# A change to a kernel

A Trainium2 kernel in raw Bass. Each change is traced through the code before it is run; then its result is given, and at the end why.

## The inputs

From the reference program:

~~~python
D_MODEL = 2048
BATCH = 1
SEQ = 256
DEPTH = 2
N_HEADS = 16
HEAD_DIM = D_MODEL // N_HEADS
BRANCH = N_HEADS * HEAD_DIM
PLE_DIM = 256
ROPE_THETA = 10000.0
SB_Q_BLOCK = 128
MOBA_BLOCK = 256
MOBA_TOPK = 3
MOBA_Q_CHUNK = 64
N_A = DEPTH // 2
N_B = DEPTH - N_A
DEEPNORM_ALPHA = (2.0 * DEPTH) ** 0.25
DEEPNORM_BETA = (8.0 * DEPTH) ** -0.25
LN_EPS = 1e-5
NEG_BIG = -1e30
kernel_name = 'yoco_stickbreak_moba_hybrid'
_drawn_inputs = setup_inputs
def setup_inputs(seed: int = 0) -> dict:
    key = jax.random.key(seed)
    ks = jax.random.split(key, 13)
    f32 = jnp.float32
    def nrm(k, shape, scale):
        return jax.random.normal(k, shape, f32) * scale
    return {
        'x': nrm(ks[0], (BATCH, SEQ, D_MODEL), 1.0),
        'p': nrm(ks[1], (DEPTH, BATCH, SEQ, PLE_DIM), 1.0),
        'w_in_a': nrm(ks[2], (N_A, D_MODEL, 4 * BRANCH), D_MODEL ** -0.5),
        'w_out_a': nrm(ks[3], (N_A, BRANCH, D_MODEL), BRANCH ** -0.5 * DEEPNORM_BETA),
        'w_kv': nrm(ks[4], (D_MODEL, 2 * BRANCH), D_MODEL ** -0.5),
        'ln_kv_g': 1.0 + nrm(ks[5], (D_MODEL,), 0.02),
        'ln_kv_b': nrm(ks[6], (D_MODEL,), 0.02),
        'w_in_b': nrm(ks[7], (N_B, D_MODEL, 2 * BRANCH), D_MODEL ** -0.5),
        'w_out_b': nrm(ks[8], (N_B, BRANCH, D_MODEL), BRANCH ** -0.5 * DEEPNORM_BETA),
        'ln_g': 1.0 + nrm(ks[9], (DEPTH, D_MODEL), 0.02),
        'ln_b': nrm(ks[10], (DEPTH, D_MODEL), 0.02),
        'w_ple': nrm(ks[11], (DEPTH, PLE_DIM, D_MODEL), PLE_DIM ** -0.5),
        'w_ple_gate': nrm(ks[12], (DEPTH, D_MODEL, D_MODEL), D_MODEL ** -0.5),
    }
def setup_inputs(seed=0):
    import zlib
    import numpy as np
    out = dict(_drawn_inputs(seed))
    spreads = {}
    factors = {'ln_kv_g': 8.0, 'ln_kv_b': 8.0}
    for name, (base, spread) in spreads.items():
        noise = np.random.default_rng([zlib.crc32(name.encode()), seed]).standard_normal(out[name].shape)
        drawn = base * np.exp(spread * noise) if base else spread * noise
        out[name] = jnp.asarray(drawn.astype(out[name].dtype))
    for name, factor in factors.items():
        out[name] = (out[name] * factor).astype(out[name].dtype)
    return out
~~~

## The kernel

This version passes the check below. Parts that the changes do not touch are left out, as marked.

~~~python
import math
from contextlib import ExitStack
import concourse.bass as bass
import numpy as np
from concourse import mybir
F32 = mybir.dt.float32
F32R = mybir.dt.float32r
BF16 = mybir.dt.bfloat16
ALU = mybir.AluOpType
ACT = mybir.ActivationFunctionType
AX = mybir.AxisListType
P = 128
NEG = -1e30
LN_EPS = 1e-5
COLS = 512
PIECE_K = 2
# ... lines 17 to 19 left out
SQUARE = 32
MOVED = 16 * (P // SQUARE) ** 2
def build(nc, xt, x, pt, w_in_a, w_out_a, w_kv, w_in_b, w_out_b, w_ple, w_ple_gate,
          ln_rows, ln_cols, rope, out):
    D, T = xt.shape
    TT = T // P
    KT = D // P
    DH = P
    HG = COLS // DH
    G = D // COLS
    PC = KT // PIECE_K
    HALF = DH // 2
    LAYERS = w_ple.shape[0]
    ALPHA = (2.0 * LAYERS) ** 0.25
    SCALE = 1.0 / math.sqrt(DH)
    SC = 3 * P
    assert TT == 2 and PC == SPLITS and LAYERS == 2 and HG == 4 and G == 4
    N_QKVZ = 0
    N_OUT = [N_QKVZ + 4 * G * PC, 0]
    N_PLE = [N_OUT[0] + G * PC, 0]
    N_GATE = [N_PLE[0] + G, 0]
    N_Q = N_GATE[0] + G * PC
    N_Z = N_Q + G * PC
    N_KV = N_Z + G * PC
    N_OUT[1] = N_KV + 2 * G * PC
    N_PLE[1] = N_OUT[1] + G * PC
    N_GATE[1] = N_PLE[1] + G - 1
# ... lines 47 to 50 left out
    C_GATE = [C_OUT[0] + G, 0]
    C_Q = C_GATE[0] + G
    C_Z = C_Q + G
    C_KV = C_Z + G
# ... lines 55 to 59 left out
    S_X2 = PC + 2 * G
    S_KV = PC + 3 * G
# ... lines 62 to 65 left out
    with ExitStack() as ctx:
        def sb(name, shape, dt=F32):
            return ctx.enter_context(nc.sbuf_tensor(name, [P, *shape], dt))
        def sem(name):
            return ctx.enter_context(nc.semaphore(name))
# ... lines 71 to 73 left out
        act0 = sb("act0", [2, KT, T], F32R)
        act1 = sb("act1", [2, KT, T], F32R)
# ... lines 76 to 82 left out
        heads = sb("heads", [3 * HG * T + 2 * 2 * SC])
        v_or_z_at = nc.sbuf_base
        v_or_z = sb("v_or_z", [TT, COLS])
        v_parts = nc.alloc_sbuf_tensor_at("v_parts", [P, 2, COLS], F32R, offset=v_or_z_at)
        stage_at = nc.sbuf_base
        stage = sb("stage", [HG * T])
# ... lines 89 to 106 left out
        acc = ctx.enter_context(nc.psum_tensor("acc", [P, 4 * COLS], F32))
        aux = ctx.enter_context(nc.psum_tensor("aux", [P, 4 * COLS], F32))
        x2_spill = nc.dram_tensor("x2_spill", [T, D], F32).ap()
        tokens = "p (t n) -> p t n"
        qn, kn, vn_a, zn = (big0[:, i * TT * COLS:(i + 1) * TT * COLS] for i in range(4))
# ... lines 112 to 114 left out
        q_all = big0[:, :].rearrange("p (h t) -> p h t", t=T)
        sz_all = big1[:, :].rearrange("p (h t) -> p h t", t=T)
        x_raw = big1[:, :].rearrange("p (k t) -> p k t", t=T)
        res = [big1[:, :].rearrange(tokens, t=TT), big0[:, :].rearrange(tokens, t=TT)]
        ple = [big0[:, :].rearrange(tokens, t=TT), big1[:, :].rearrange(tokens, t=TT)]
        HT = HG * T
# ... lines 121 to 124 left out
        gain = heads[:, 0:D]
        offset = heads[:, D:2 * D]
        NS = P // SQUARE
        def squares(ap):
# ... lines 129 to 135 stand in the diff
        roped_rows = heads[:, 2 * HT:3 * HT].rearrange(tokens, t=TT)
        stage_kt = stage[:, :].rearrange("p (k t) -> p k t", t=T)
        stage_tn = stage[:, :].rearrange(tokens, t=TT)
        p_raw = stage[:, 0:PIECE_K * T].rearrange("p (k t) -> p k t", t=T)
# ... lines 140 to 146 left out
        aux_kt = [aux[:, 0:HT].rearrange("p (k t) -> p k t", t=T),
                  aux[:, HT:2 * HT].rearrange("p (k t) -> p k t", t=T)]
        def acc_of(parity):
            if isinstance(parity, int):
                return acc[:, parity * 2 * COLS:(parity + 1) * 2 * COLS].rearrange(tokens, t=TT)
            return acc[:, bass.ts(parity, 2 * COLS)].rearrange(tokens, t=TT)
        def quarter(ap, c):
            return ap[:, HG * c:HG * c + HG] if isinstance(c, int) else ap[:, bass.ds(c * HG, HG)]
        def columns(ap, c):
            return ap[:, :, COLS * c:COLS * c + COLS] if isinstance(c, int) else ap[:, :, bass.ts(c, COLS)]
# ... lines 157 to 176 left out
        q_group_ready = sem("pool_q_group_ready")
        masks_done = sem("act_masks_done")
        hi_ready = sem("act_hi_ready")
        act_hi = sem("act_operand_hi")
        p_hi = sem("act_p_hi")
        qT_ready = sem("act_qT_ready")
# ... lines 183 to 193 left out
        sz_ready = sem("act_sz_ready")
        ple_evac = sem("act_ple_evac")
        sig_ready = sem("act_sig_ready")
        normed_1 = sem("act_normed_1")
        lo_ready = sem("dve_lo_ready")
        act_ready = sem("dve_operand_ready")
        p_ready = sem("dve_p_ready")
        chunk_evac = sem("dve_chunk_evac")
# ... lines 202 to 212 left out
        roped = sem("dve_roped")
# ... lines 214 to 217 left out
        moments_done = sem("dve_moments_done")
        var_done = sem("dve_var_done")
# ... lines 220 to 230 stand in the diff
        p_kept = sem("act_p_kept")
        last_product = sem("dve_last_product")
        qT_psum = sem("pe_qT_psum")
        kT_psum = sem("pe_kT_psum")
        scores_ready = sem("pe_scores_ready")
        cum_ready = sem("pe_cum_ready")
        probsT_psum = sem("pe_probsT_psum")
        pv_done = sem("pe_pv_done")
        zT_psum = sem("pe_zT_psum")
        lnT_psum = sem("pe_lnT_psum")
        x2T_psum = sem("pe_x2T_psum")
        block = ctx.enter_context(nc.Block())
        @block.sync
        def _(sp):
            def load(n, r, matrix, j, c):
                rows = matrix[j * PIECE_K * P:(j + 1) * PIECE_K * P, :]
                cols = rows[:, c * COLS:(c + 1) * COLS] if isinstance(c, int) else rows[:, bass.ts(c, COLS)]
                if not isinstance(n, int) or n >= RAWS:
                    sp.wait_ge(lo_ready, n - RAWS + 1)
                sp.dma_start(raw[:, r % RAWS], cols.rearrange("(k p) n -> p k n", p=P)) \
                    .then_inc(w_landed[r % RAWS], 16)
            def load_chunk(n, base, matrix, c, after=None):
                for j in range(PC):
# ... lines 254 to 275 stand in the diff
                    rows = slice((j * PIECE_K + i) * P, (j * PIECE_K + i + 1) * P)
                    sp.dma_start(x_raw[:, PIECE_K * j + i], xt[rows, :]).then_inc(x_sem, 16)
                    sp.dma_start(raw[:, j, i], wa[rows, 0:COLS]).then_inc(w_sem, 16)
            for j in range(RAWS, PC):
                sp.dma_start(x_raw[:, PIECE_K * j:PIECE_K * (j + 1), :],
                             xt[j * PIECE_K * P:(j + 1) * PIECE_K * P, :].rearrange("(k p) t -> p k t", p=P)) \
                    .then_inc(x_landed[j], 16)
                load(j, j, wa, j, 0)
# ... lines 284 to 295 stand in the diff
                    load(n + i, (n + i) % SPLITS, w_out, j, c)
                    for step in after.get(i, ()):
# ... lines 298 to 309 stand in the diff
            load_out_ple_gate(1, w_out_b[0], {})
            load(N_LAST, N_LAST % SPLITS, w_ple[1], 0, G - 1)
            with sp.Fori(0, G - 1) as c:
                sp.wait_ge(x2_ready, c + (G + 1))
                sp.dma_start(out[:, bass.ts(c, COLS)].rearrange("(t p) n -> p t n", p=P),
                             columns(res[1], c)).then_inc(out_stored, 16)
            for i, (t, lo, hi) in enumerate(LAST_PARTS):
                sp.wait_ge(x2_ready, 2 * G + i)
# ... lines 318 to 321 left out
        def _(pool):
# ... lines 323 to 357 left out
            pool.wait_ge(act_ready, S_OUT[0] + G)
            load_ln_rows(0)
            inverse_std(0)
            with pool.Fori(0, G) as c:
                pool.wait_ge(x2_ready, c + 1)
                pool.dma_start(x2_spill[:, bass.ts(c, COLS)].rearrange("(t p) n -> p t n", p=P),
                               columns(res[0], c)).then_inc(x2_spilled, 16)
            inverse_std(1)
            with pool.Fori(0, G) as g:
                pool.wait_ge(qT_ready, g + (G + 1))
                pool.wait_ge(scores_ready, g * 2 + 2 * G)
                nc.gpsimd.tensor_copy(qT[:, :, 0:P], quarter(q_all, g)[:, :, 0:P]).then_inc(q_group_ready, 1)
            pool.wait_ge(q_group_ready, G)
            pool.wait_ge(q_lo, 2 * G)
            pool.wait_ge(x2_spilled, 16 * G)
# ... lines 373 to 375 left out
            pool.wait_ge(act_ready, S_OUT[1] + G)
# ... lines 377 to 379 left out
        def _(act):
            def split(n, r):
# ... lines 382 to 384 left out
                nc.scalar.activation(w_hi[:, r], raw[:, r % RAWS], ACT.Copy).then_inc(hi_ready, 1)
            def pieces(n, base, after=None, count=PC, before=None):
                for j in range(count):
                    for step in (before or {}).get(j, ()):
                        step()
                    if not isinstance(n, int) or n + j + SPLITS < PIECES:
                        split(n + (j + SPLITS), (base + j) % SPLITS)
                    for step in (after or {}).get(j, ()):
                        step()
# ... lines 394 to 401 stand in the diff
                nc.scalar.activation(by_square(q_parts[:, 0]), qT_x, ACT.Copy, scale=SCALE).then_inc(q_hi, 1)
            def k_copies(k):
                act.wait_ge(k_moved, k * MOVED + MOVED)
                nc.scalar.activation(by_square(k_own), kT_x[:, 1::TT], ACT.Copy).then_inc(kT_ready, 1)
                nc.scalar.activation(by_square(k_parts[:, 0]), kT_x[:, 0::TT], ACT.Copy).then_inc(k_hi, 1)
            def values_hi(k):
                act.wait_ge(piece_used, k * (4 * PC) + 3 * PC)
                nc.scalar.activation(v_parts[:, 0], acc_of(0)[:, 0], ACT.Copy).then_inc(v_hi, 1)
# ... lines 410 to 417 left out
            def queries_hi_b(k):
                nc.scalar.activation(q1_parts[:, 0], quarter(q_all, k - G)[:, :, P:T], ACT.Copy).then_inc(q_hi, 1)
# ... lines 420 to 423 left out
            def exp_abs(k, b):
# ... lines 425 to 427 left out
                nc.scalar.activation(prob[:, b], prob[:, b], ACT.Exp, scale=-1.0).then_inc(exp_done, 1)
# ... lines 429 to 432 left out
            def softplus_hi(k, b):
                act.wait_ge(sp_ready, k * 2 + (b + 1))
                nc.scalar.activation(sp_parts[:, 0, b], prob[:, b], ACT.Copy).then_inc(sp_hi, 1)
# ... lines 436 to 451 stand in the diff
                    for h in range(2):
                        lo, hi = (0, P) if t == 0 else (P, SC)
                        i = 2 * t + h
                        last = nc.scalar.activation(prob[:, b, h, lo:hi], aux_b[:, 2 * b + h, lo:hi], ACT.Exp,
                                                    bias=neg_max[:, b, i:i + 1],
                                                    accum_out=row_sum[:, b, i:i + 1])
                last.then_inc(probs_raw, 1)
# ... lines 459 to 472 left out
            for j in range(RAWS, PC):
                act.wait_ge(x_landed[j], 16)
                part = slice(PIECE_K * j, PIECE_K * (j + 1))
# ... lines 476 to 506 left out
            def ple_out(layer, c):
                act.wait_ge(piece_used, N_PLE[layer] + c + 1)
                src = (aux if c < 2 else acc)[:, (c % 2) * 2 * COLS:(c % 2 + 1) * 2 * COLS]
                nc.scalar.activation(columns(ple[layer], c), src.rearrange(tokens, t=TT), ACT.Copy) \
                    .then_inc(ple_evac, 1)
            def normalise(k, src, dst):
                act.wait_ge(shift_done, k + 1)
                nc.scalar.activation(dst[:, 1], src[:, 1], ACT.Identity, bias=shift[:, 1:2],
                                     scale=rstd[:, 1:2]).then_inc(normed_1, 1)
            def full_hi(k, c):
                act.wait_ge(full_ready, k + 1)
                operand_hi(act0, stage_kt, c)
            def sigmoid_gate(layer, c, parity):
                act.wait_ge(piece_used, c * PC + (N_GATE[layer] + PC))
# ... lines 521 to 531 stand in the diff
                nc.scalar.activation(p_last, p_act.bitcast(F32), ACT.Copy).then_inc(p_kept, 1)
            def out_ple_gate(layer, after_out):
                n = N_OUT[layer]
# ... lines 535 to 542 left out
                turns |= {1: full_step[2:3], 2: [keep_p]} if layer else {2: full_step[2:3]}
                pieces(n, n, count=G - layer, before=turns)
# ... lines 545 to 551 stand in the diff
                    for t in range(TT):
                        act.wait_ge(*((tile_0_done, LAYERS + 1) if t == 0 else (piece_used, N_LAST)))
                        act.wait_ge(x2_ready, 2 * G - 1)
                        nc.scalar.activation(stage_tn[:, t], acc_of((G - 1) % 2)[:, t], ACT.Sigmoid) \
                            .then_inc(sig_ready, 1)
            out_ple_gate(0, gate_group(G - 1))
            def ln_hi(c):
# ... lines 559 to 576 stand in the diff
            def after_k_b(k):
                return {0: [lambda: probsT_copies(k, 0)], 1: [lambda: probsT_copies(k, 1)],
                        4: [lambda: gated_hi(k, k - G)]}
            with act.Fori(0, G - 1) as g:
# ... lines 581 to 586 left out
        def _(dve):
# ... lines 588 to 591 left out
            def pieces(n, base, after=None, count=PC, before=None):
                for j in range(count):
                    for step in (before or {}).get(j, ()):
                        step()
                    if not isinstance(n, int) or n + j + SPLITS < PIECES:
                        split(n + (j + SPLITS), (base + j) % SPLITS)
                    for step in (after or {}).get(j, ()):
                        step()
            def operand_lo(s, dst, src, c):
                dve.wait_ge(act_hi, s + 1)
                nc.vector.tensor_tensor(quarter(dst[:, 1], c), src, quarter(dst[:, 0], c).bitcast(F32),
                                        ALU.subtract).then_inc(act_ready, 1)
            def evacuate(n_end, parity, dst):
                dve.wait_ge(piece_used, n_end)
# ... lines 606 to 614 stand in the diff
                                               op0=ALU.max, op1=ALU.add).then_inc(sp_raw, 1)
                dve.wait_ge(sp_raw, k * 2 + (b + 1))
                for h in range(2):
                    diagonal = prob[:, b, h].rearrange("p (s c) -> p s c", c=P)[:, 0:3:2]
                    last = nc.vector.tensor_tensor(diagonal, diagonal,
                                                   past[:, :].unsqueeze(1).broadcast_to((P, 2, P)), ALU.mult)
                last.then_inc(sp_ready, 1)
# ... lines 622 to 673 left out
            def chunk_end(n, parity, dst):
                return {PC - 1: [lambda: evacuate(n + PC, parity, dst)]}
# ... lines 676 to 724 left out
            def statistics(r, c):
                for t in range(TT):
                    s = stats[:, t, c, :] if isinstance(c, int) else stats[:, t, bass.ds(c, 1), :]
                    last = nc.vector.bn_stats(s, r[:, t])
                last.then_inc(stats_done, 1)
            def find_shift(k):
                dve.wait_ge(stats_done, G * (k + 1))
                for t in range(TT):
                    last = nc.vector.bn_aggr(moments[:, t], stats[:, t])
                last.then_inc(moments_done, 1)
                dve.wait_ge(moments_done, k + 1)
                nc.vector.tensor_scalar(var_eps[:, :], moments[:, :, 1], LN_EPS, None, ALU.add).then_inc(var_done, 1)
                dve.wait_ge(rstd_done, k + 1)
                nc.vector.scalar_tensor_tensor(out=shift[:, :], in0=moments[:, :, 0], scalar=-1.0, in1=rstd[:, :],
                                               op0=ALU.mult, op1=ALU.mult).then_inc(shift_done, 1)
                dve.wait_ge(shift_done, k + 1)
# ... lines 741 to 756 stand in the diff
                dve.wait_ge(p_hi, layer + 1)
                nc.vector.tensor_tensor(p_act[:, 1], p_raw, p_act[:, 0].bitcast(F32), ALU.subtract) \
                    .then_inc(p_ready, 1)
            def gain_and_offset(layer, c):
                e = c + layer * G
                x1 = columns(res[layer], c)
                cols = slice(c * COLS, (c + 1) * COLS) if isinstance(c, int) else bass.ts(c, COLS)
                row = lambda r: r[:, cols].unsqueeze(1).broadcast_to((P, TT, COLS))
                dve.wait_ge(ln_rows_landed, 32 * (layer + 1))
                dve.wait_ge(normed_1, 2 * layer * G + G)
# ... lines 767 to 773 stand in the diff
                dve.wait_ge(ple_evac, G * (layer + 1) - layer)
# ... lines 775 to 796 stand in the diff
                               if c < G - 1}
                       | {G * PC - 1: [lambda: add_last_residual(layer), lambda: find_shift(2 * layer)]
                          + [lambda r=r: normalise(r, r) for r in x1] + turned[0]})
# ... lines 800 to 810 stand in the diff
                    gain_and_offset(layer, c)
                    dve.wait_ge(x1_ready, 2 * G)
                    for i, (t, lo, hi) in enumerate(LAST_PARTS):
# ... lines 814 to 816 left out
                        nc.vector.tensor_tensor(gate, aux_b[:, i, lo:hi], gate, ALU.mult).then_inc(last_product, 1)
                        dve.wait_ge(last_product, i + 1)
                        nc.vector.tensor_tensor(r, r, gate, ALU.add).then_inc(x2_ready, 1)
            out_ple_gate(0, gate_steps(G - 1))
            def rotate(n_end, parity):
                dve.wait_ge(piece_used, n_end)
                src = acc_of(parity).rearrange("p t (h d) -> p t h d", d=DH)
                first, second = src[:, :, :, 0:HALF], src[:, :, :, HALF:DH]
# ... lines 825 to 827 left out
                nc.vector.tensor_tensor(rope_tmp[:, :, :, 0:HALF], second, sin, ALU.mult).then_inc(rope_mul, 1)
                nc.vector.tensor_tensor(rope_tmp[:, :, :, HALF:DH], first, sin, ALU.mult).then_inc(chunk_evac, 1)
            def rotate_end(k, c_evac):
                dve.wait_ge(rope_mul, k + 1)
                dve.wait_ge(chunk_evac, c_evac)
                nc.vector.tensor_tensor(roped_out[:, :, :, 0:HALF], roped_out[:, :, :, 0:HALF],
# ... lines 834 to 855 stand in the diff
            def row_max(k, b):
                dve.wait_ge(scores_ready, k * 2 + (b + 1))
                mask_scores(k, b, future)
                dve.wait_ge(masked, k * 2 + (b + 1))
                for t, (lo, hi) in enumerate(((0, P), (P, SC))):
                    last = nc.vector.tensor_reduce(out=neg_max[:, b, 2 * t:2 * t + 2],
                                                   in_=aux_b[:, 2 * b:2 * b + 2, lo:hi],
                                                   axis=AX.X, op=ALU.max, negate=True)
                last.then_inc(neg_max_ready, 1)
            def divide(k, b):
# ... lines 866 to 869 left out
                for t, (lo, hi) in enumerate(((0, P), (P, SC))):
                    part = prob[:, b, :, lo:hi]
                    last = nc.vector.tensor_tensor(
# ... lines 873 to 910 left out
        def _(pe):
# ... lines 912 to 931 left out
            def chunk(n, base, operand, parity, c, quarters=None, after=None, last=False):
                if not isinstance(c, int) or c >= 2:
                    pe.wait_ge(chunk_evac, c - 1)
                for j in range(PC):
                    halves = quarters == S_X and j < RAWS
                    if quarters == S_X:
                        if not halves:
                            pe.wait_ge(act_ready, j + 1)
                    elif quarters is not None and j % 2 == 0:
                        pe.wait_ge(act_ready, quarters + j // 2 + 1)
                    piece(n + j, (base + j) % SPLITS, operand, range(PIECE_K * j, PIECE_K * (j + 1)),
                          acc_of(parity), j == 0, j == PC - 1, by_token=last and j == PC - 1, halves=halves)
                    for step in (after or {}).get(j, ()):
                        step()
            def transposes(src, dst, signal):
                for i in range(HG):
                    for t in range(TT):
                        mm = nc.tensor.transpose(dst[:, i, t * P:(t + 1) * P], src[:, t, i * P:(i + 1) * P],
                                                 ident[:, :])
                mm.then_inc(signal, 1)
# ... lines 952 to 1012 left out
            chunk(c * PC, 0, act0, 0, c, after=after_v(G - 1, c))
            chunk((c + 1) * PC, 0, act0, 1, c + 1, after=after_z(G - 1, c + 1))
# ... lines 1015 to 1021 stand in the diff
                    if j == 0:
                        pe.wait_ge(chunk_evac, C_OUT[layer] + c - 1)
                    if c == 0 and j % 2 == 0:
                        pe.wait_ge(act_ready, S_OUT[layer] + j // 2 + 1)
# ... lines 1026 to 1029 left out
            def ple_and_gate(layer):
                k = 2 * G * layer
                s = S_GATE[layer]
                def turn(i):
# ... lines 1034 to 1050 left out
                n, c0 = N_GATE[layer], C_GATE[layer]
                pe.wait_ge(ple_evac, layer * G + G - 1)
                chunk(n, n, act0, 0, c0, quarters=s, after={1: [lambda: turn(3)]})
# ... lines 1054 to 1061 stand in the diff
                    last_ple_product()
            def last_ple_product():
                r = N_LAST % SPLITS
                pe.wait_ge(lo_ready, N_LAST + 1)
                pe.wait_ge(p_kept, 1)
                for bank, (t, lo, hi) in enumerate(LAST_PARTS):
                    for i in range(PIECE_K):
                        p_hi_t, p_lo_t = (p_last[:, s, i, t * P:(t + 1) * P] for s in range(2))
                        dst = aux_b[:, bank, lo:hi]
                        nc.tensor.matmul(dst, p_hi_t, w_hi[:, r, i, lo:hi], start=i == 0, stop=False)
# ... lines 1072 to 1098 stand in the diff
                transposes(roped_rows, aux_kt[1], kT_psum)
            def query_scores(k, b):
# ... lines 1101 to 1111 left out
            def probs_turn(k, b):
                pe.wait_ge(probs_ready, (k - G) * 2 + (b + 1))
                for i in range(2):
                    for s in range(3):
# ... lines 1116 to 1129 stand in the diff
            def after_k_b(k, v_chunk):
# ... lines 1131 to 1137 stand in the diff
                c = g * 2 + (C_KV + 1)
                chunk(n, N_KV, act0, 1, c, after=after_v_b(g + G))
                chunk(n + PC, N_KV, act0, 0, c + 1, after=after_k_b(g + G, c))
# ... lines 1141 to 1175 left out
~~~

## The check

Each version is built for the chip and then run in the instruction-level simulator with its race detector on. The run must end, and the outputs must be finite and agree with the reference within bounds. A version can fail by a data race, a semaphore race, a deadlock, NaN or inf, wrong values, a read of memory that it has not written, or a refusal by the build. The simulator fills memory that was never written with NaN and refuses most reads of bytes that still belong to an earlier tile.

## Change 1, to the kernel above

~~~diff
--- before.py
+++ after.py
@@ -129,7 +129,13 @@
             return ap.rearrange("p (a x c) -> p x a c", a=NS, c=SQUARE)
         def by_square(ap):
             return ap.rearrange("p h (t a c) -> p (h t) a c", a=NS, c=SQUARE)
-        kT_x, qT_x, gt_x = (squares(ap) for ap in (heads[:, 0:HT], heads[:, HT:2 * HT], heads[:, 2 * HT + 4 * SC:]))
+        def turned_rows(ap):
+            return ap.rearrange("p t (h b c) -> p t h b c", b=NS, c=SQUARE)
+        def turned_squares(ap):
+            return ap.rearrange("p (b h t c) -> p t h b c", b=NS, h=HG, t=TT)
+        vz_flat = v_or_z.rearrange("p t n -> p (t n)")
+        kT_flat, qT_flat, gt_flat = heads[:, 0:HT], heads[:, HT:2 * HT], heads[:, 2 * HT + 4 * SC:]
+        kT_x, qT_x, gt_x, stage_x = (squares(ap) for ap in (kT_flat, qT_flat, gt_flat, stage[:, :]))
         sz_a = zn.rearrange("p (h t) -> p h t", t=T)
         rope_tmp = heads[:, 0:HT].rearrange("p (t h d) -> p t h d", t=TT, d=DH)
         roped_out = heads[:, 2 * HT:3 * HT].rearrange("p (t h d) -> p t h d", t=TT, d=DH)
@@ -220,11 +226,15 @@
         shift_done = sem("dve_shift_done")
         normed_0 = sem("dve_normed_0")
         full_ready = sem("dve_full_ready")
-        x2_sum = sem("dve_x2_sum")
         x2_ready = sem("dve_x2_ready")
         q_moved = sem("dma_q_moved")
         k_moved = sem("dma_k_moved")
         z_moved = sem("dma_z_moved")
+        x2_moved = sem("dma_x2_moved")
+        ln_moved = sem("dma_ln_moved")
+        q_turned = sem("dve_q_turned")
+        x2_turned = sem("dve_x2_turned")
+        ln_turned = sem("dve_ln_turned")
         piece_used = sem("pe_piece_used")
         tile_0_done = sem("pe_tile_0_done")
         last_ple = sem("pe_last_ple")
@@ -254,22 +264,34 @@
                     load(n + j, (base + j) % SPLITS, matrix, j, c)
                     for step in (after or {}).get(j, ()):
                         step()
-            def exchange(turned, count, dst, src, moved, group):
-                if group == 0:
-                    sp.wait_ge(turned, count)
-                rows = slice(group * SQUARE, (group + 1) * SQUARE)
-                for g in range(NS):
-                    sp.dma_start(dst[g * SQUARE:(g + 1) * SQUARE, group * HT // NS:(group + 1) * HT // NS],
-                                 src[rows, g * HT // NS:(g + 1) * HT // NS]).then_inc(moved, 16)
-            def q_exchange(c, first=PC // 2 - 1):
-                return {first + i: [lambda i=i: exchange(chunk_evac, c + 1, heads[:, HT:2 * HT], qn, q_moved, i)]
-                        for i in range(NS)}
-            def k_exchange(c, first=PC // 2 - 1):
-                return {first + i: [lambda i=i: exchange(chunk_evac, c + 1, heads[:, 0:HT], kn, k_moved, i)]
-                        for i in range(NS)}
-            def z_exchange(c, first=PC // 2 - 1):
-                return {first + i: [lambda i=i: exchange(chunk_evac, c + 1, heads[:, 2 * HT + 4 * SC:], zn, z_moved, i)]
-                        for i in range(NS)}
+            def exchange(turned, count, dst, src, moved, at):
+                def group(i):
+                    if i == 0:
+                        sp.wait_ge(turned, count)
+                    rows = slice(i * SQUARE, (i + 1) * SQUARE)
+                    for g in range(NS):
+                        sp.dma_start(dst[g * SQUARE:(g + 1) * SQUARE, i * HT // NS:(i + 1) * HT // NS],
+                                     src[rows, g * HT // NS:(g + 1) * HT // NS]).then_inc(moved, 16)
+                return {j: [lambda i=i: group(i) for i in range(NS) if at[i] == j] for j in at}
+            SOON, LATE, MIDDLE = (3, 4, 5, 6), (5, 5, 6, 6), (1, 1, 2, 2)
+            def q_exchange_a(c):
+                return exchange(chunk_evac, c + 1, qT_flat, qn, q_moved, SOON)
+            def k_exchange_a(c):
+                return exchange(chunk_evac, c + 1, kT_flat, kn, k_moved, SOON)
+            def z_exchange_a(c, first=0):
+                return exchange(chunk_evac, c + 1, gt_flat, zn, z_moved, [first + j for j in SOON])
+            def x2_exchange(c):
+                return exchange(x2_turned, c + 1, stage[:, :], vz_flat, x2_moved, LATE)
+            def ln_exchange(c):
+                return exchange(ln_turned, c + 1, gt_flat, stage[:, :], ln_moved, MIDDLE)
+            def q_exchange(c):
+                return exchange(q_turned, c + 1, qT_flat, kT_flat, q_moved, LATE)
+            def z_exchange(c):
+                def silu_done():
+                    sp.wait_ge(sz_ready, c + G)
+                steps = exchange(chunk_evac, c + (C_Z + 1), gt_flat, vz_flat, z_moved, SOON)
+                steps[SOON[0]] = [silu_done] + steps[SOON[0]]
+                return steps
             wa = w_in_a[0]
             for j in range(RAWS):
                 for i, (x_sem, w_sem) in enumerate(((x_half_landed[j], w_half_landed[j]), (x_landed[j], w_landed[j]))):
@@ -284,12 +306,12 @@
             load_chunk(PC, 0, wa, G)
             with sp.Fori(0, G - 1) as g:
                 n = g * (4 * PC) + 2 * PC
-                load_chunk(n, 0, wa, g + 2 * G, q_exchange(g * 4))
-                load_chunk(n + PC, 0, wa, g + 3 * G, k_exchange(g * 4 + 1))
+                load_chunk(n, 0, wa, g + 2 * G, q_exchange_a(g * 4))
+                load_chunk(n + PC, 0, wa, g + 3 * G, k_exchange_a(g * 4 + 1))
                 load_chunk(n + 2 * PC, 0, wa, g + 1)
-                load_chunk(n + 3 * PC, 0, wa, g + 1 + G, z_exchange(g * 4 + 3))
-            load_chunk(N_OUT[0] - 2 * PC, 0, wa, 3 * G - 1, q_exchange(4 * G - 4))
-            load_chunk(N_OUT[0] - PC, 0, wa, 4 * G - 1, k_exchange(4 * G - 3))
+                load_chunk(n + 3 * PC, 0, wa, g + 1 + G, z_exchange_a(g * 4 + 3))
+            load_chunk(N_OUT[0] - 2 * PC, 0, wa, 3 * G - 1, q_exchange_a(4 * G - 4))
+            load_chunk(N_OUT[0] - PC, 0, wa, 4 * G - 1, k_exchange_a(4 * G - 3))
             def load_out_ple_gate(layer, w_out, after):
                 n = N_OUT[layer]
                 for i, (c, j) in enumerate(OUT_ORDER):
@@ -298,12 +320,25 @@
                         step()
                 for c in range(G - layer):
                     load(N_PLE[layer] + c, (N_PLE[layer] + c) % SPLITS, w_ple[layer], 0, c)
-                with sp.Fori(0, G) as c:
-                    load_chunk(c * PC + N_GATE[layer], N_GATE[layer], w_ple_gate[layer], c)
-            load_out_ple_gate(0, w_out_a[0], z_exchange(4 * G - 1, PC + PC // 2 - 1))
-            with sp.Fori(0, 2 * G) as c:
-                load_chunk(c * PC + N_Q, N_Q, w_in_b[0], c)
-            with sp.Fori(0, G) as g:
+                if layer:
+                    with sp.Fori(0, G) as c:
+                        load_chunk(c * PC + N_GATE[1], N_GATE[1], w_ple_gate[1], c)
+                else:
+                    with sp.Fori(0, 2) as c:
+                        load_chunk(c * PC + N_GATE[0], N_GATE[0], w_ple_gate[0], c)
+                    with sp.Fori(2, G) as c:
+                        load_chunk(c * PC + N_GATE[0], N_GATE[0], w_ple_gate[0], c, x2_exchange(c - 2))
+            load_out_ple_gate(0, w_out_a[0], z_exchange_a(4 * G - 1, PC))
+            wb = w_in_b[0]
+            load_chunk(N_Q, N_Q, wb, 0, x2_exchange(G - 2))
+            load_chunk(N_Q + PC, N_Q, wb, 1)
+            with sp.Fori(2, G + 2) as c:
+                load_chunk(c * PC + N_Q, N_Q, wb, c, ln_exchange(c - 2) | q_exchange(c - 2))
+            with sp.Fori(G + 2, 2 * G) as c:
+                load_chunk(c * PC + N_Q, N_Q, wb, c, z_exchange(c - (G + 2)))
+            load_chunk(N_KV, N_KV, w_kv, 0, z_exchange(G - 2))
+            load_chunk(N_KV + PC, N_KV, w_kv, G, z_exchange(G - 1))
+            with sp.Fori(1, G) as g:
                 n = g * (2 * PC) + N_KV
                 load_chunk(n, N_KV, w_kv, g)
                 load_chunk(n + PC, N_KV, w_kv, g + G)
@@ -394,8 +429,8 @@
             def operand_hi(dst, src, c):
                 nc.scalar.activation(quarter(dst[:, 0], c), src, ACT.Copy).then_inc(act_hi, 1)
             def copy_qT(k, dst):
-                act.wait_ge(qT_psum, k - (G - 1))
-                nc.scalar.activation(dst, aux_kt[0], ACT.Copy, scale=SCALE).then_inc(qT_ready, 1)
+                act.wait_ge(q_moved, k * MOVED + MOVED)
+                nc.scalar.activation(by_square(dst), qT_x, ACT.Copy, scale=SCALE).then_inc(qT_ready, 1)
             def q_copies(k):
                 act.wait_ge(q_moved, k * MOVED + MOVED)
                 nc.scalar.activation(by_square(q_scaled), qT_x, ACT.Copy, scale=SCALE).then_inc(qT_ready, 1)
@@ -436,16 +471,15 @@
             def stick_weights(k, b):
                 act.wait_ge(masked, k * 2 + (b + 1))
                 nc.scalar.activation(prob[:, b], scores_of(b), ACT.Exp).then_inc(w_ready, 1)
-            def silu_z(k, dst, src):
-                act.wait_ge(zT_psum, k - (G - 1))
-                nc.scalar.activation(dst, src, ACT.Silu).then_inc(sz_ready, 1)
+            def silu_z(k, dst):
+                act.wait_ge(z_moved, k * MOVED + MOVED)
+                nc.scalar.activation(by_square(dst), gt_x, ACT.Silu).then_inc(sz_ready, 1)
             def gated_hi(k, c):
                 act.wait_ge(gated, k + 1)
                 operand_hi(act1, gt, c)
             def silu_z_group(k):
                 act.wait_ge(act_ready, k + S_OUT[0])
-                act.wait_ge(z_moved, k * MOVED + MOVED)
-                nc.scalar.activation(by_square(sz_a), gt_x, ACT.Silu).then_inc(sz_ready, 1)
+                silu_z(k, sz_a)
             def softmax_exp(k, b):
                 act.wait_ge(neg_max_ready, (k - G) * 2 + (b + 1))
                 for t in range(TT):
@@ -521,11 +555,14 @@
                 if not isinstance(c, int) or c + layer > 0:
                     act.wait_ge(x2_ready, c + layer * G)
                 if layer == 0 and not isinstance(c, int):
-                    act.wait_ge(x2T_psum, c)
+                    act.wait_ge(act_ready, c + S_X2)
                 nc.scalar.activation(stage_tn, acc_of(parity), ACT.Sigmoid).then_inc(sig_ready, 1)
             def x2_hi(c):
-                act.wait_ge(x2T_psum, c + 1)
-                operand_hi(act1, aux_kt[0], c)
+                act.wait_ge(x2_moved, c * MOVED + MOVED)
+                nc.scalar.activation(by_square(quarter(act1[:, 0], c)), stage_x, ACT.Copy).then_inc(act_hi, 1)
+            def last_x2_hi():
+                act.wait_ge(x2T_psum, 1)
+                operand_hi(act1, aux_kt[0], G - 1)
             def keep_p():
                 act.wait_ge(p_ready, LAYERS)
                 act.wait_ge(piece_used, N_PLE[1])
@@ -545,7 +582,7 @@
                 n = N_GATE[layer]
                 pieces(n, n, {PC - 1: [lambda: sigmoid_gate(layer, 0, 0)]}, before={0: full_step[3:4]})
                 with act.Fori(1, G - layer) as c:
-                    pieces(c * PC + n, n, ({3: [lambda: x2_hi(c - 1)]} if layer == 0 else {})
+                    pieces(c * PC + n, n, ({6: [lambda: x2_hi(c - 1)]} if layer == 0 else {})
                            | {PC - 1: [lambda: sigmoid_gate(layer, c, c % 2)]})
                 if layer:
                     pieces(n + (G - 1) * PC, n, count=1)
@@ -559,18 +596,16 @@
                 full_hi(c + G, c)
             def normalise_x2(c):
                 normalise(1, columns(res[0], c), v_or_z)
-            pieces(N_Q, N_Q, {2: [lambda: x2_hi(G - 1)], 3: [lambda: normalise_x2(0)], 6: [lambda: ln_hi(0)]})
+            pieces(N_Q, N_Q, {2: [last_x2_hi], 3: [lambda: normalise_x2(0)]})
             with act.Fori(1, G) as c:
-                pieces(c * PC + N_Q, N_Q, {2: [lambda: copy_qT(c + (G - 1), quarter(q_all, c - 1))],
-                                           3: [lambda: normalise_x2(c)], 5: [lambda: ln_hi(c)]})
-            pieces(N_Z, N_Z, {2: [lambda: copy_qT(2 * G - 1, quarter(q_all, G - 1))]})
+                pieces(c * PC + N_Q, N_Q, {2: [lambda: ln_hi(c - 1)], 3: [lambda: normalise_x2(c)],
+                                           6: [lambda: copy_qT(c + (G - 1), quarter(q_all, c - 1))]})
+            pieces(N_Z, N_Z, {2: [lambda: ln_hi(G - 1)], 6: [lambda: copy_qT(2 * G - 1, quarter(q_all, G - 1))]})
             act.wait_ge(x2_spilled, 16 * G)
             with act.Fori(1, G) as c:
-                pieces(c * PC + N_Z, N_Z,
-                       {2: [lambda: silu_z(c + (G - 1), quarter(sz_all, c - 1), aux_kt[0])]})
+                pieces(c * PC + N_Z, N_Z, {5: [lambda: silu_z(c + (G - 1), quarter(sz_all, c - 1))]})
             act.wait_ge(act_ready, S_KV + G)
-            pieces(N_KV, N_KV, {2: [lambda: silu_z(2 * G - 1, quarter(sz_all, G - 1), aux_kt[0])],
-                                5: [lambda: queries_hi_b(G)]})
+            pieces(N_KV, N_KV, {5: [lambda: silu_z(2 * G - 1, quarter(sz_all, G - 1)), lambda: queries_hi_b(G)]})
             def after_v_b(k, n):
                 return {2: [lambda: k_copies_b(k)], 4: [lambda: softmax_exp(k, 0)],
                         5: [lambda: softmax_exp(k, 1)], 7: [lambda: values_hi_b(k, n + PC)]}
@@ -606,9 +641,7 @@
                 nc.vector.tensor_scalar(dst, acc_of(parity), 1.0, None, ALU.mult).then_inc(chunk_evac, 1)
             def turn_squares(n_end, parity, dst):
                 dve.wait_ge(piece_used, n_end)
-                nc.vector.transpose(dst.rearrange("q (p h t c) -> q t h p c", p=NS, h=HG, t=TT),
-                                    acc_of(parity).rearrange("q t (h p c) -> q t h p c", p=NS, h=HG)) \
-                    .then_inc(chunk_evac, 1)
+                nc.vector.transpose(turned_squares(dst), turned_rows(acc_of(parity))).then_inc(chunk_evac, 1)
             def softplus(k, b):
                 dve.wait_ge(ln_done, k * 2 + (b + 1))
                 nc.vector.scalar_tensor_tensor(out=prob[:, b], in0=scores_of(b), scalar=0.0, in1=prob[:, b],
@@ -741,16 +774,20 @@
             def normalise(src, dst):
                 nc.vector.tensor_scalar(dst[:, 0], src[:, 0], rstd[:, 0:1], shift[:, 0:1],
                                         ALU.mult, ALU.add).then_inc(normed_0, 1)
-            def full_quarter(k, c, pair, which, s):
-                dve.wait_ge(lnT_psum, k + 1)
-                dve.wait_ge(act_ready, s)
+            def full_quarter(c, src, which):
                 for i in range(HG):
                     if isinstance(c, int):
                         g, b = (ln_col[:, which, s, HG * c + i:HG * c + i + 1] for s in range(2))
                     else:
                         g, b = (ln_col[:, which, s, bass.ds(c * HG + i, 1)] for s in range(2))
-                    last = nc.vector.tensor_scalar(stage_kt[:, i], aux_kt[pair][:, i], g, b, ALU.mult, ALU.add)
+                    dst, part = (stage_kt[:, i], src[:, i]) if which < LAYERS else \
+                        (by_square(stage_kt[:, i:i + 1]), src[:, TT * i:TT * (i + 1)])
+                    last = nc.vector.tensor_scalar(dst, part, g, b, ALU.mult, ALU.add)
                 last.then_inc(full_ready, 1)
+            def gate_quarter(k, c, layer, s):
+                dve.wait_ge(lnT_psum, k + 1)
+                dve.wait_ge(act_ready, s)
+                full_quarter(c, aux_kt[c % 2], layer)
             def full_lo(s, c):
                 operand_lo(s, act0, stage_kt, c)
             def split_p(layer):
@@ -767,7 +804,7 @@
                 nc.vector.tensor_tensor(x1, x1, row(gain), ALU.mult).then_inc(gained, 1)
                 dve.wait_ge(gained, e + 1)
                 nc.vector.tensor_tensor(x1, x1, row(offset), ALU.add).then_inc(x1_ready, 1)
-            def add_ple(layer, c):
+            def add_ple(layer, c, turn=False):
                 e = c + layer * G
                 r = columns(res[layer], c)
                 dve.wait_ge(sig_ready, e + 1)
@@ -775,22 +812,26 @@
                 nc.vector.tensor_tensor(stage_tn, stage_tn, columns(ple[layer], c), ALU.mult).then_inc(chunk_evac, 1)
                 dve.wait_ge(chunk_evac, c + (C_GATE[layer] + 1))
                 dve.wait_ge(x1_ready, e + 1)
-                if layer:
-                    nc.vector.tensor_tensor(r, r, stage_tn, ALU.add).then_inc(x2_ready, 1)
-                else:
-                    nc.vector.tensor_tensor(stage_tn, r, stage_tn, ALU.add).then_inc(x2_sum, 1)
-                    dve.wait_ge(x2_sum, e + 1)
-                    nc.vector.tensor_scalar(r, stage_tn, 1.0, None, ALU.mult).then_inc(x2_ready, 1)
-                    statistics(stage_tn, c)
+                nc.vector.tensor_tensor(r, r, stage_tn, ALU.add).then_inc(x2_ready, 1)
+                if layer == 0:
+                    dve.wait_ge(x2_ready, e + 1)
+                    if turn:
+                        nc.vector.transpose(turned_squares(vz_flat), turned_rows(r)).then_inc(x2_turned, 1)
+                    statistics(r, c)
             def x2_lo(c):
-                operand_lo(c + S_X2, act1, aux_kt[0], c)
+                dve.wait_ge(act_hi, c + (S_X2 + 1))
+                nc.vector.tensor_tensor(by_square(quarter(act1[:, 1], c)), stage_x,
+                                        by_square(quarter(act1[:, 0], c)).bitcast(F32), ALU.subtract) \
+                    .then_inc(act_ready, 1)
+            def last_x2_lo():
+                operand_lo(S_X2 + G - 1, act1, aux_kt[0], G - 1)
             def out_ple_gate(layer, after_out):
                 n = N_OUT[layer]
                 s = S_GATE[layer]
                 k = 2 * G * layer
                 ends = {OUT_ORDER.index((c, PC - 1)): c for c in range(G)}
                 x1 = [columns(res[layer], c) for c in range(G)]
-                turned = [[lambda c=c: full_quarter(k + c, c, c % 2, layer, s + c), lambda c=c: full_lo(s + c, c)]
+                turned = [[lambda c=c: gate_quarter(layer * G + c, c, layer, s + c), lambda c=c: full_lo(s + c, c)]
                           for c in range(G)]
                 pieces(n, n, after_out | {12: [lambda: split_p(layer)]}, G * PC,
                        before={i: [lambda c=c, i=i: add_residual(layer, c, i + 1)] for i, c in ends.items()
@@ -800,11 +841,16 @@
                 pieces(N_PLE[layer], N_PLE[layer], count=G - layer,
                        before={0: turned[1], 2 - layer: turned[2]})
                 n = N_GATE[layer]
-                pieces(n, n, {4: [lambda: gain_and_offset(layer, 0)], PC - 1: [lambda: add_ple(layer, 0)]},
+                pieces(n, n, {4: [lambda: gain_and_offset(layer, 0)], PC - 1: [lambda: add_ple(layer, 0, layer == 0)]},
                        before={0: turned[3]})
-                with dve.Fori(1, G - layer) as c:
-                    pieces(c * PC + n, n, ({3: [lambda: x2_lo(c - 1)]} if layer == 0 else {})
-                           | {5: [lambda: gain_and_offset(layer, c)], PC - 1: [lambda: add_ple(layer, c)]})
+                with dve.Fori(1, G - 1) as c:
+                    pieces(c * PC + n, n, ({6: [lambda: x2_lo(c - 1)]} if layer == 0 else {})
+                           | {5: [lambda: gain_and_offset(layer, c)],
+                              PC - 1: [lambda: add_ple(layer, c, layer == 0)]})
+                if layer == 0:
+                    c = G - 1
+                    pieces(n + c * PC, n, {5: [lambda: gain_and_offset(0, c)], 6: [lambda: x2_lo(c - 1)],
+                                           PC - 1: [lambda: add_ple(0, c)]})
                 if layer:
                     c = G - 1
                     pieces(n + c * PC, n, count=1)
@@ -834,22 +880,37 @@
                                         rope_tmp[:, :, :, 0:HALF], ALU.subtract)
                 nc.vector.tensor_tensor(roped_out[:, :, :, HALF:DH], roped_out[:, :, :, HALF:DH],
                                         rope_tmp[:, :, :, HALF:DH], ALU.add).then_inc(roped, 1)
+            def turn_queries(k):
+                dve.wait_ge(roped, k + 1)
+                nc.vector.transpose(turned_squares(kT_flat), turned_rows(roped_rows)).then_inc(q_turned, 1)
             def q_end(c, parity):
                 return {PC - 1: [lambda: rotate(c * PC + (N_Q + PC), parity),
-                                 lambda: rotate_end(c, c + (C_Q + 1))]}
+                                 lambda: rotate_end(c, c + (C_Q + 1)), lambda: turn_queries(c)]}
             def normalise_x2(c):
                 normalise(columns(res[0], c), v_or_z)
+            def turn_normed(c):
+                dve.wait_ge(normed_0, c + (G + 1))
+                dve.wait_ge(normed_1, c + (G + 1))
+                nc.vector.transpose(turned_squares(stage[:, :]), turned_rows(v_or_z)).then_inc(ln_turned, 1)
             def ln_quarter(c):
-                return [lambda: full_quarter(c + G, c, 1, 2, c + S_KV), lambda: full_lo(c + S_KV, c)]
+                dve.wait_ge(ln_moved, c * MOVED + MOVED)
+                full_quarter(c, gt_x, LAYERS)
+            def ln_lo(c):
+                full_lo(c + S_KV, c)
+            def z_end(c, parity):
+                def earlier_moved():
+                    dve.wait_ge(z_moved, c * MOVED + (G * MOVED))
+                return {PC - 1: [earlier_moved, lambda: turn_squares(c * PC + (N_Z + PC), parity, vz_flat)]}
             dve.wait_ge(tables_landed, 32)
-            pieces(N_Q, N_Q, {2: [lambda: x2_lo(G - 1), lambda: find_shift(1), lambda: normalise_x2(0)],
-                               6: ln_quarter(0)} | q_end(0, 0))
+            pieces(N_Q, N_Q, {2: [last_x2_lo, lambda: find_shift(1), lambda: normalise_x2(0)],
+                              4: [lambda: turn_normed(0)]} | q_end(0, 0))
             with dve.Fori(1, G) as c:
-                pieces(c * PC + N_Q, N_Q, {3: [lambda: normalise_x2(c)], 5: ln_quarter(c)} | q_end(c, c % 2))
-            pieces(N_Z, N_Z, chunk_end(N_Z, 0, v_or_z[:, :, :]))
+                pieces(c * PC + N_Q, N_Q, {2: [lambda: ln_quarter(c - 1)], 3: [lambda: ln_lo(c - 1), lambda: normalise_x2(c)],
+                                           4: [lambda: turn_normed(c)],
+                                           6: [lambda: dve.wait_ge(q_moved, c * MOVED + (G * MOVED))]} | q_end(c, c % 2))
+            pieces(N_Z, N_Z, {2: [lambda: ln_quarter(G - 1)], 3: [lambda: ln_lo(G - 1)]} | z_end(0, 0))
             with dve.Fori(1, G) as c:
-                n = c * PC + N_Z
-                pieces(n, N_Z, chunk_end(n, c % 2, v_or_z[:, :, :]))
+                pieces(c * PC + N_Z, N_Z, z_end(c, c % 2))
             def k_end(n, g):
                 return {PC - 1: [lambda: rotate(n + PC, 0),
                                  lambda: rotate_end(g + G, g * 2 + (C_KV + 1))]}
@@ -1015,7 +1076,7 @@
             def ln_turn(k, c, pair, layer, src):
                 pe.wait_ge(normed_0, k + 1)
                 pe.wait_ge(normed_1, k + 1)
-                transposes(src if c is None else columns(src, c), aux_kt[pair], lnT_psum)
+                transposes(columns(src, c), aux_kt[pair], lnT_psum)
             def out_projection(layer, after_out):
                 for i, (c, j) in enumerate(OUT_ORDER):
                     n = N_OUT[layer] + i
@@ -1054,8 +1115,7 @@
                 if layer == 0:
                     pe.wait_ge(ple_evac, G)
                 with pe.Fori(1, G - layer) as c:
-                    chunk(c * PC + n, n, act0, c % 2, c + c0,
-                          after={3: [lambda: x2_turn(c - 1)]} if layer == 0 else None)
+                    chunk(c * PC + n, n, act0, c % 2, c + c0)
                 if layer:
                     c = G - 1
                     chunk(c * PC + n, n, act0, c % 2, c + c0, last=True)
@@ -1072,27 +1132,11 @@
                         nc.tensor.matmul(dst, p_hi_t, w_lo[:, r, i, lo:hi], start=False, stop=False)
                         mm = nc.tensor.matmul(dst, p_lo_t, w_hi[:, r, i, lo:hi], start=False, stop=i == PIECE_K - 1)
                     mm.then_inc(last_ple, 1)
-            def x2_turn(c):
-                pe.wait_ge(x2_ready, c + 1)
-                pe.wait_ge(act_ready, c + S_X2)
-                transposes(stage_tn, aux_kt[0], x2T_psum)
+            def last_x2_turn():
+                pe.wait_ge(x2_ready, G)
+                transposes(columns(res[0], G - 1), aux_kt[0], x2T_psum)
             out_projection(0, {})
             ple_and_gate(0)
-            def ln_step(c):
-                if not isinstance(c, int):
-                    pe.wait_ge(full_ready, c + G)
-                ln_turn(c + G, None, 1, 0, v_or_z)
-            def q_turn_b(c):
-                pe.wait_ge(roped, c + 1)
-                if isinstance(c, int) and c == 0:
-                    pe.wait_ge(act_ready, S_X2 + G)
-                else:
-                    pe.wait_ge(qT_ready, c + G)
-                transposes(roped_rows, aux_kt[0], qT_psum)
-            def z_turn_b(c):
-                pe.wait_ge(chunk_evac, c + (C_Z + 1))
-                pe.wait_ge(sz_ready, c + G)
-                transposes(v_or_z, aux_kt[0], zT_psum)
             def k_turn_b(k):
                 pe.wait_ge(roped, k + 1)
                 pe.wait_ge(gated, k)
@@ -1116,14 +1160,9 @@
                         mm = nc.tensor.transpose(aux_b[:, 2 * b + i, s * P:(s + 1) * P],
                                                  prob[:, b, i, s * P:(s + 1) * P], ident[:, :])
                 mm.then_inc(probsT_psum, 1)
-            chunk(N_Q, N_Q, act1, 0, C_Q, quarters=S_X2,
-                  after={2: [lambda: x2_turn(G - 1)], 6: [lambda: ln_step(0)]})
-            with pe.Fori(1, G) as c:
-                chunk(c * PC + N_Q, N_Q, act1, c % 2, c + C_Q,
-                      after={2: [lambda: q_turn_b(c - 1)], 5: [lambda: ln_step(c)]})
-            chunk(N_Z, N_Z, act1, 0, C_Z, after={2: [lambda: q_turn_b(G - 1)]})
-            with pe.Fori(1, G) as c:
-                chunk(c * PC + N_Z, N_Z, act1, c % 2, c + C_Z, after={2: [lambda: z_turn_b(c - 1)]})
+            chunk(N_Q, N_Q, act1, 0, C_Q, quarters=S_X2, after={2: [last_x2_turn]})
+            with pe.Fori(1, 2 * G) as c:
+                chunk(c * PC + N_Q, N_Q, act1, c % 2, c + C_Q)
             def after_v_b(k):
                 return {2: [lambda: k_turn_b(k)], 4: [lambda: query_scores(k, 0)],
                         5: [lambda: query_scores(k, 1)]}
@@ -1131,7 +1170,7 @@
                 return {0: [lambda: probs_turn(k, 0)], 1: [lambda: probs_turn(k, 1)],
                         3: [lambda: weigh_values(k, 0, v_chunk, v1_parts, v_or_z, w1_parts)],
                         4: [lambda: weigh_values(k, 1, v_chunk, v1_parts, v_or_z, w1_parts)]}
-            chunk(N_KV, N_KV, act0, 0, C_KV, quarters=S_KV, after={2: [lambda: z_turn_b(G - 1)]})
+            chunk(N_KV, N_KV, act0, 0, C_KV, quarters=S_KV)
             pe.wait_ge(sz_ready, 2 * G)
             with pe.Fori(0, G - 1) as g:
                 n = g * (2 * PC) + (N_KV + PC)
~~~

### Trace

**Step 1. The diff in order.**
- Views: `turned_rows`, `turned_squares`, `vz_flat` (all of `v_or_z`), `kT_flat`, `qT_flat`, `gt_flat` and `stage_x` are named.
- Semaphores: `x2_sum` goes; `x2_moved`, `ln_moved`, `q_turned`, `x2_turned` and `ln_turned` come.
- SP: `exchange` returns a step table; x2, ln, q and z exchanges join the layer-0 gate, N_Q, N_Z and first N_KV loads.
- ACT: `copy_qT`, `silu_z` and `x2_hi` read squares in SBUF; the last x2 quarter still comes from `aux_kt[0]`. Step positions move.
- DVE: `full_quarter` is split, `add_ple` adds in place and turns, `x2_lo` reads `stage_x`; `turn_queries`, `turn_normed`, `z_end` and `ln_lo` are new.
- - PE: `x2_turn`, `ln_step`, `q_turn_b` and `z_turn_b` go; `last_x2_turn` is new.

**Step 2. Is the layout right?** The turn puts row 32i+c, feature (h, b, p) at partition 32i+p, column (b h t c). The exchange copies rows of group i, column block g, to partition group g, column block i. The result at partition 32g+p, column (a=i, x=(h t), c) is feature h·128+32g+p of token t·128+32i+c. `by_square` orders tokens as (t a c), so the halves agree. For ln, `src[:, TT * i:TT * (i + 1)]` is [P,2,4,32], and `by_square(stage_kt[:, i:i+1])` has the same shape. The DVE turns 32×32 blocks only, which the Trainium skill's VectorE page states, and c=32 fits.

**Step 3. Step tables.** `SOON`=(3,4,5,6) equals the old `PC // 2 - 1` start with PC=8. `LATE` repeats keys, but each key's list holds both groups. `ln_exchange | q_exchange` has keys {1,2} and {5,6}, so nothing is lost. One exchange is 16 DMAs of 16, which is 256 = `MOVED`.

**Step 4. x2, layer-0 gate.** Chunk 0 ends with `r += stage`, a wait on `x2_ready` and the turn into `vz_flat`, `x2_turned`=1. SP reaches exchange 0 in gate chunk 2's load at j=5 and 6, split while chunk 1 runs. ACT `x2_hi(0)` stands after j=6 of chunk 1 and waits `x2_moved`≥256. Can SP be stuck behind it? Load 6 precedes groups 2 and 3, and needs `lo_ready` only for piece 6−RAWS of that chunk; ACT's j=6 split has already run. No cycle. Exchange 2 sits in N_Q chunk 0's load, split during gate chunk 3, where `x2_hi(2)` waits 768.

**Step 5. May stage be overwritten early?** The exchange's `x2_turned` wait follows DVE's last use of the product. Sigmoid c then writes stage after `act.wait_ge(act_ready, c + S_X2)`; `x2_lo(c-1)` raises it to exactly that. The next turn into `vz_flat` follows `x2_lo(c-1)`, which waits `act_hi`, which follows ACT's wait for the whole of `x2_moved`. Both are closed.

**Step 6. The last quarter.** `add_ple(0, 3)` does not turn. PE waits `x2_ready`≥4 and transposes after j=2 of N_Q; x2T_psum becomes 1, which `last_x2_hi` awaits. The chunk asks `act_ready`≥S_X2+3 at j=4 and S_X2+4 at j=6. The fourth is made at DVE j=2, behind the PE transpose at j=2, so it is available. Former users of `aux_kt[0]` include gate quarter 2 and PLE; both precede on DVE or `ple_evac`.

**Step 7. ln path.** Chunk 0: DVE normalises at j=2, ACT at j=3, `turn_normed(0)` at j=4 waits both at G+1=5. The exchange rides chunk 2's load at j=1,2; DVE `ln_quarter(0)` waits 256 after j=2 of chunk 1, and load 2 is before the last groups. Does ACT's `normalise_x2(1)` overwrite `v_or_z` while DVE still turns it? ACT's `ln_hi(0)` at j=2 waits `full_ready`≥5, which follows `ln_moved` and therefore the turn. The write comes at j=3, later. `turn_normed(1)` into stage follows `ln_lo(0)`, which waits `act_hi` of the ACT reader. The last, c=3, is loaded with chunk 5 and consumed in N_Z chunk 0.

**Step 8. Overlaps in heads.** HT=1024 and SC=384, so heads has 4608 columns and `gt_flat` is 3584..4608. That overlaps `offset` (2048..4096), and `qT_flat` overlaps `gain`. Their last layer-0 reads are in DVE gate chunk 3, before `ln_turned` and `q_turned`. `roped_rows` is 2048..3072, disjoint from `gt_flat`.

**Step 9. q path.** `kT_flat` is also `rope_tmp`. `turn_queries` waits `roped`≥c+1, after rope_tmp's last reads. Before the next rotation DVE waits `q_moved`≥(G+c)·256: for c=1, 1280, that is 1024 of layer A plus exchange 0. The exchange is in chunk 2's load at j=5,6, reachable by then. `qT_flat` reuse: ACT copies at j=6 of chunk c+1; its j=7 split follows, DVE must split that piece from `w_hi`, and only then turns the next queries. ScalarE is strict FIFO in the skill's queue notes. The wait inside DVE's `split` is in left-out lines.

**Step 10. z path.** z c turns at PC−1 of N_Z chunk c after `z_moved`≥(G+c)·256, so `vz_flat` is free. SP's next write into `gt_flat` waits `sz_ready`≥c+G, which silu c−1 gives. Silu c−1 is after j=5 of N_Z chunk c; the group at j=6 needs load 6, which needs nothing from ACT beyond j=5 for any RAWS≥1. The final exchange rides N_KV+PC's load, and silu 3 is at j=5 of N_KV. `z_exchange(0)` meets `ln_quarter(3)`, finished earlier in N_Z chunk 0 on DVE.

**Step 11. Removed waits and counters.** `lnT_psum` now rises G per layer, and `gate_quarter(layer * G + c)` asks for that. `full_ready` and `normed` still rise three times G, matching k=2G in layer 1. PE chunk numbers c+C_Q for c=1..7 keep `chunk_evac` and parity, since G is even. `statistics(r, c)` gives four counts for `find_shift(1)`. Each moved counter's next increments follow a turn that follows its previous waiter.

**Step 12. Operands.** The SBUF-source transposes differ from the PSUM one at most in a larger t step. All new tensors start at partition 0. `v_or_z.rearrange` is called on the tensor rather than a slice, and tensor-level `rearrange` is part of the interface.

**Step 13. Weighing.** No fault was met. The riskiest new access is the exchange into `gt_flat` or `qT_flat` over a previous reader; `sp.wait_ge(sz_ready, c + G)` closes the first, and the split order closes the second. The forecast is a pass, with leftover risk in unseen aliases of stage and `v_or_z`.

Verdict before the run: it passes the check (chance of passing: 77 in 100).

### Result

The version failed with a data race.

~~~text
RaceCondition: Single-core race (core 0)
WRITE(heads) without proper synchronization with prior op WRITE(heads) which is Pool instruction #33, but this WRITE is only synchronized with Pool instructions through #32. The current op is SDMA packets on HWDGE queue of SP (qSPDynamicHW) engines 0,1,2,3,4,5,6,7,8,9,10,11,12,13,14,15 (#530 on engine 0).
Prior Instruction I-1455 :  PL TensorCopy out=[dt.float32@heads_set+1024:[[4608, 128], [256, 4], [1, 128]]] in=[dt.float32@big0_set:R[Pool_tmp_1462][[4096, 128], [256, 4], [1, 128]]]  update:S[pool_q_group_ready]++1
Current Instruction I-879 :  SP DMACopy wait:S[dve_q_turned]>=R[SP_tmp_827] out=[dt.float32@heads_set+1024:[[4608, 32], [1, 256]]] in=[dt.float32@heads_set:[[4608, 32], [1, 256]]] queue=qSPDynamicHW mode=Copy oob_is_err=True cce_op=AluOpType.bypass single_packet=False ant_dge_precooked=False  update:S[dma_q_moved]+=16
~~~

## Trying a fix

The message sets a Pool `TensorCopy` (Pool #33) into `heads` from column 1024 against a later SP DMA into the same columns, gated on `dve_q_turned`; SP is ordered only through Pool #32. With HT=1024 those columns are `qT` and now `qT_flat`. The Pool loop at g=0 waits `qT_ready`≥G+1 and `scores_ready`≥2G, so it runs after the first layer-B `copy_qT`. Change 1's `q_exchange` lands exchanges 1 to 3 in `qT_flat` afterwards, racing with the copy and overwriting the kept queries. Steps 8 and 9 weighed only other users. The copy must follow the last `copy_qT`, which makes `qT_ready` 2G=8. Gating SP instead would order the accesses but still lose the queries. Later g already wait for layer-B scores.

~~~diff
--- before.py
+++ after.py
@@ -400,5 +400,5 @@
             inverse_std(1)
             with pool.Fori(0, G) as g:
-                pool.wait_ge(qT_ready, g + (G + 1))
+                pool.wait_ge(qT_ready, 2 * G)
                 pool.wait_ge(scores_ready, g * 2 + 2 * G)
                 nc.gpsimd.tensor_copy(qT[:, :, 0:P], quarter(q_all, g)[:, :, 0:P]).then_inc(q_group_ready, 1)
~~~

The eighth `qT_ready` comes from an ACT copy that waited `q_moved`≥2048, so every exchange into `qT_flat` and its last reader precede the Pool copy. ACT reaches that count in N_Z chunk 0 without needing `q_group_ready`, so no cycle is seen. The remaining risk lies in the z path and layer-B aliases, which the first fault may have hidden; their printed waits appear closed, so a pass is likelier than not. Chance of passing: 82 in 100.

The patched version passed the check.

The run confirms that Pool's group-0 copy only had to wait for the last `copy_qT`, and that the z path and the later phases hold no fault that the check finds; the patched version was not run on a chip. The patch cures the fault and keeps the whole change.

## Why change 1 failed

The rule is that two accesses to the same bytes from an engine and a DMA queue, at least one of them a write, must be ordered by a wait, an explicit drain or a chain of these; the message reports two writes without that order; the Trainium skill's overview likewise calls unsynchronised access a real hazard. Before the change, queries were transposed into `aux_kt[0]` and `copy_qT` read PSUM, so no exchange wrote these columns in the N_Q phase.

The code leaves harm on a chip possible (not run): later squares may overwrite group 0's queries, or Pool may spoil squares that ACT still reads.

The trace in hindsight. Step 9 went wrong. It treated ACT as the only other user of the region ("`qT_flat` reuse: ACT copies at j=6 of chunk c+1") and did not ask who else writes it. Step 8 checked `gt_flat` and `qT_flat` in `heads` against `gain`, `offset` and `roped_rows`, but omitted `qT`. No step visited Pool, and the diff has no Pool hunk.

The printed Pool line `nc.gpsimd.tensor_copy(qT[:, :, 0:P], quarter(q_all, g)[:, :, 0:P])`, gated for g=0 by `qT_ready` at 5, should have raised the question. `qT`'s own definition is not printed, yet its name matches `qT_x` and `qT_flat`, and `copy_qT` is the very producer that step 9 followed. Putting 5 against the final count 8 shows three exchanges that may still be outstanding.

Step 13's "the split order closes the second" holds for ACT's read but is too narrow to make the access safe: split order ties ACT to DVE and says nothing of Pool's write. Its "No fault was met" is true of the trace's own search and wrong as a verdict on the code.

To carry over. When a change turns a region of a shared buffer into a DMA target in a new phase, list every engine that writes or reads that region in that phase, including engines the diff does not touch, and check for each of them that a wait, an explicit drain or a chain of these orders it against every transfer that touches its bytes, in the order that keeps the data. A reader of one transfer needs to wait for that transfer only, provided the next transfer comes after the read; a write whose data must outlast the transfers has to follow the last of them and its readers.
